# Hybrid transformer block with dilated and top-k attention, gating and SwiGLU feed-forward

A Trainium2 kernel in Tile, and a series of changes to it. Each change is traced through the code, then its result is given.

Each piece of a weight chunk is fetched on SP into a `raw` tile, copied by ScalarE into an F32R high part `whi`, and its residue `wlo` is computed on the Vector engine or GpSimd; `mm3` then sums three products on the PE. Projections are cut into parts in `queue`, and `fill` and `drain` run them between the 36 attention steps, which score, normalise, transpose and multiply two half-heads at a time. Most activations share the 39 slots of tag `k2`, while weights share 5 `raw`, 8 `whi` and 8 `wlo` slots. During attention only the PE is held to code order; Tile places the semaphores and may reorder other ready work, but the tiles of a tag take slots in code order. The gated attention outputs then pass through `w_out`, a feed-forward stage and a final normalisation.

## The inputs

The reference program's inputs, by name, type and shape:

~~~text
x: float32 [1, 512, 1024]
norm_mix: float32 [1, 1024]
w_in: float32 [1, 1024, 4808]
w_up_a: float32 [1, 512, 1024]
w_up_b: float32 [1, 512, 1024]
w_out: float32 [1, 1024, 1024]
norm_ffn: float32 [1, 1024]
w_gate: float32 [1, 1024, 2816]
w_up: float32 [1, 1024, 2816]
w_down: float32 [1, 2816, 1024]
norm_final: float32 [1024]
~~~

## The kernel

This version passes the check below.

~~~python
import math
from contextlib import ExitStack, contextmanager
import numpy as np
import concourse.bass as bass
import concourse.tile as tile
from concourse import mybir
from concourse._compat import with_exitstack
from concourse.masks import make_identity
F32 = mybir.dt.float32
F32R = mybir.dt.float32r
AF = mybir.ActivationFunctionType
ALU = mybir.AluOpType
P = 128
T = 512
D = 1024
KT = D // P
NB = T // P
HD = 64
NH = 8
DFF = 2816
NF = DFF // P
D_IN = 4808
TOPK = 128
EPS = 1e-6
NEG = -1.0e30
LOWEST = -3.0e38
ATTN_SCALE = HD ** -0.5
IDX_SCALE = (64 ** -0.5) * (8 ** -0.5)
QA, KA, VA, QB, KB, VB, QI, KI, WI, GA, GB = (
    0, 512, 1024, 1536, 2048, 2112, 2176, 2688, 2752, 2760, 3784)
@with_exitstack
def hybrid_block(ctx: ExitStack, tc: tile.TileContext, x, norm_mix, w_in, w_up_a, w_up_b, w_out,
                 norm_ffn, w_gate, w_up, w_down, norm_final, c_rope, c_ropeT, c_mask, out):
    nc = tc.nc
    x2 = x.rearrange("b t d -> (b t) d")
    out2 = out.rearrange("b t d -> (b t) d")
    win, wua, wub, wo = w_in[0], w_up_a[0], w_up_b[0], w_out[0]
    wg, wu, wd = w_gate[0], w_up[0], w_down[0]
    const = ctx.enter_context(tc.tile_pool(name="const", bufs=1))
    kp = ctx.enter_context(tc.tile_pool(name="kp", bufs=1))
    small = ctx.enter_context(tc.tile_pool(name="small", bufs=4))
    at_stack = ExitStack()
    wp = ctx.enter_context(tc.tile_pool(name="wp", bufs=1))
    ap = at_stack.enter_context(tc.tile_pool(name="ap", bufs=1))
    levels = {}
    @contextmanager
    def level(n):
        saved = tc.cur_priority
        tc.cur_priority = levels.get(n, 1000000 * n)
        try:
            yield
        finally:
            levels[n] = tc.cur_priority
            tc.cur_priority = saved
    def k2(dt=F32, name="k2"):
        return kp.tile([P, 512], dt, tag="k2", bufs=K2, name=name)
    K2 = 39
    RAW, WB = 5, 8
    NFP = 12
    TKL = 4
    VAB = 3
    LOWB = 1
    PRE = 2
    DV = 0
    LEAD = 8
    GAT = (1, 2, 5)
    UPA = 4
    RES = 4
    NQB = 20
    SW1, SW2 = (0,), (1,)
    SQD = (0, 1)
    WPER = (1, 0, 1)
    NWARM = 12
    W2A = 4
    SPB2 = 2
    PH = (-1,)
    IA, IB, IC = 3, 3, 3
    W2B = 4
    GSX, GSQ = 1, nc.sync
    WB0 = 2
    GTF = 1
    NSB = 2
    SQ = {0: (), 1: (0, 1), 2: (2, 3)}
    GROUPS = ((0,), (1,), (2, 3))
    KLP = 1
    SPA = (3, 3, 2, 1)
    SPB = 3
    TK = (1, 1, 1)
    DVE_T = 99
    MARGIN = 3
    ET = mybir.EngineType
    MENG = {ET.PE, ET.DVE, ET.Activation, ET.Pool}
    RT1, RT2, RT3 = 1, 1, 1
    PLO = [(0, 1)]
    PLOA = (1,)
    YB = 4
    DOTF = 1.0
    ident = const.tile([P, P], F32, name="ident")
    make_identity(nc, ident)
    xs = []
    tc.cur_priority = 1000000
    def load_x(b):
        halves = []
        for h in range(2):
            t = k2(name=f"x_{b}_{h}")
            nc.sync.dma_start(t, x2[b * P:(b + 1) * P, h * 512:(h + 1) * 512])
            halves.append(t)
        return halves
    WMAX = 512
    cnt = [0]
    MAN = [False]
    class Chunk:
        def __init__(self, src, cols, kts=KT, per=2, pool_lo=None):
            self.cols, self.kts, self.per, self.pool_lo = cols, kts, per, pool_lo
            self.n = sum(c for _, c in cols)
            self.sv = src.rearrange("(k p) c -> p k c", p=P)
            self.res, self.pending, self.fetched = [], None, []
        def done(self):
            return len(self.res) == self.kts and self.pending is None
        def view(self, tile_):
            return tile_[:, :self.per * self.n].rearrange("p (a c) -> p a c", a=self.per)
        def fetch(self):
            k0 = len(self.res) + self.per * len(self.fetched)
            raw = self.view(wp.tile([P, WMAX], F32, tag="raw", bufs=RAW, name="raw"))
            o = 0
            for c0, cn in self.cols:
                nc.sync.dma_start(raw[:, :, o:o + cn], self.sv[:, k0:k0 + self.per, c0:c0 + cn])
                o += cn
            self.fetched.append(raw)
        def more(self):
            if self.pending:
                raw, hi, lo = self.pending
                cnt[0] += 1
                who = self.pool_lo or PLO[0]
                eng = nc.gpsimd if who[cnt[0] % len(who)] else nc.vector
                eng.tensor_tensor(lo, raw, hi.bitcast(F32), op=ALU.subtract)
                self.pending = None
                return
            if not self.fetched:
                self.fetch()
            raw = self.fetched.pop(0)
            hi = self.view(wp.tile([P, WMAX], F32R, tag="whi", bufs=WB, name="whi"))
            lo = self.view(wp.tile([P, WMAX], F32R, tag="wlo", bufs=WB, name="wlo"))
            nc.scalar.activation(hi, raw, AF.Copy)
            self.res += [(hi[:, j], lo[:, j]) for j in range(self.per)]
            self.pending = (raw, hi, lo)
        def __getitem__(self, k):
            while k >= len(self.res) or (self.pending and k >= len(self.res) - self.per):
                self.more()
            return self.res[k]
    def chunk(*args, **kw):
        c = Chunk(*args, **kw)
        while not c.done():
            c.more()
        return c
    coming = []
    def ahead():
        while coming and coming[0].done():
            coming.pop(0)
        if coming:
            coming[0].more()
    def stream(*args, **kw):
        c = Chunk(*args, **kw)
        return lambda: c
    def mm3(o, l, r, start, stop):
        nc.tensor.matmul(o, l[0], r[0], start=start, stop=False)
        nc.tensor.matmul(o, l[1], r[0], start=False, stop=False)
        nc.tensor.matmul(o, l[0], r[1], start=False, stop=stop)
    ps = ctx.enter_context(tc.tile_pool(name="ps", bufs=1, space=bass.MemoryType.PSUM))
    def acc(name="acc"):
        return ps.tile([P, 512], F32, tag="acc", bufs=3, name=name)
    def trp(name="tr"):
        return ps.tile([P, 512], F32, tag="tr", bufs=2, name=name)
    def sps(name="s"):
        return ps.tile([P, 512], F32, tag="s", bufs=3, name=name)
    gs = const.tile([16, P], F32, name="gs")
    start = ExitStack()
    start.enter_context(tc.manual_schedule())
    warm = const.tile([P, 1], F32, name="warm")
    nc.scalar.activation(warm, ident[:, 0:1], AF.Sqrt)
    if GSX:
        xs.append(load_x(0))
    GSQ.dma_start(gs[0:8, :], norm_mix.rearrange("o (k p) -> (o k) p", p=P))
    GSQ.dma_start(gs[8:16, :], norm_ffn.rearrange("o (k p) -> (o k) p", p=P))
    if not GSX:
        xs.append(load_x(0))
    W_I1 = Chunk(win, [(QI, 256)], pool_lo=SW1)
    W_I2 = Chunk(win, [(QI + 256, 328)], per=1, pool_lo=SW2)
    for i in range(4):
        W_I1.fetch()
    for b in range(1, NB):
        xs.append(load_x(b))
    W_I2.fetch()
    rope = k2(name="rope").rearrange("p (b s d) -> p b s d", b=NB, s=2)
    nc.sync.dma_start(rope, c_rope)
    ropeT = ap.tile([P, 2, 512], F32, name="ropeT")
    wt = acc("warm")
    for _ in range(NWARM):
        nc.tensor.transpose(wt[:, :P], ident, ident)
    gT = const.tile([P, 16], F32, name="gT")
    def turn_g():
        gp = acc("gp")
        nc.tensor.transpose(gp[:, :16], gs, ident[:16, :16])
        nc.vector.tensor_copy(gT, gp[:, :16])
    if GTF:
        turn_g()
    def rstd_of(v, n, name, r=None, scaled=False):
        q = [small.tile([P, n], F32, tag=f"rstd{i}", name=f"{name}_{i}") for i in range(3)]
        t = small.tile([P, n], F32, tag="rstd_t", name=f"{name}_t")
        nc.scalar.activation(q[0], v, AF.Sqrt)
        nc.vector.reciprocal(q[0], q[0])
        for i, three in ((0, 3.0), (1, 12.0)):
            if n == 1:
                nc.vector.scalar_tensor_tensor(t, q[i], v, q[i], op0=ALU.mult, op1=ALU.mult)
            else:
                nc.vector.tensor_tensor(t, q[i], q[i], op=ALU.mult)
                nc.vector.tensor_tensor(t, t, v, op=ALU.mult)
            nc.vector.scalar_tensor_tensor(q[i + 1], t, three, q[i], op0=ALU.subtract, op1=ALU.mult)
        if scaled:
            return q[2]
        r = const.tile([P, n], F32, name=f"{name}_r") if r is None else r
        nc.vector.tensor_scalar(r, q[2], 0.0625, None, op0=ALU.mult)
        return r
    def mean_sq(s0, s1, n, name):
        v = small.tile([P, n], F32, tag="rstd_v", name=f"{name}_v")
        nc.vector.tensor_scalar(v, s0, 1.0 / D, EPS, op0=ALU.mult, op1=ALU.add)
        nc.vector.scalar_tensor_tensor(v, s1, 1.0 / D, v, op0=ALU.mult, op1=ALU.add)
        return v
    def row_bcast(r, name, alloc, pool=None):
        p_ = alloc("rb")
        for b in range(NB):
            nc.tensor.transpose(p_[:, b * P:(b + 1) * P], r[:, b:b + 1].to_broadcast([P, P]), ident)
        t = pool.tile([P, 512], F32, name=name) if pool else k2(name=name)
        nc.vector.tensor_copy(t, p_)
        return t
    hT = [(k2(F32R, f"hTh{k}"), k2(F32R, f"hTl{k}")) for k in range(KT)]
    rs1 = const.tile([P, NB], F32, name="rs1")
    def turn_x(bs, kk):
        n = len(bs)
        p_ = [alloc("xT") for alloc in ((trp, sps) if kk else (sps, trp))]
        for j in range(4):
            for i, b in enumerate(bs):
                k = kk + j
                nc.tensor.transpose(p_[j % 2][:, (j // 2 * n + i) * P:(j // 2 * n + i + 1) * P],
                                    xs[b][k // 4][:, (k % 4) * P:(k % 4 + 1) * P], ident)
        return p_
    def split_x(p_, bs, kk):
        n = len(bs)
        c = slice(bs[0] * P, (bs[-1] + 1) * P)
        for j in range(4):
            k = kk + j
            hi, lo = hT[k]
            src = p_[j % 2][:, j // 2 * n * P:(j // 2 + 1) * n * P]
            nc.scalar.activation(hi[:, c], src, AF.Copy, scale=gT[:, k:k + 1])
            nc.vector.scalar_tensor_tensor(lo[:, c], src, gT[:, k:k + 1], hi[:, c].bitcast(F32), op0=ALU.mult, op1=ALU.subtract)
            yield
    ssh = const.tile([P, NB, 2], F32, name="ssh")
    def square_x(b):
        for h in range(2):
            jk = ap.tile([P, 512], F32, tag="sm", bufs=4, name="junk")
            if SQD[h]:
                nc.vector.scalar_tensor_tensor(jk, xs[b][h], 1.0, xs[b][h], op0=ALU.mult, op1=ALU.mult, accum_out=ssh[:, b, h:h + 1])
            else:
                nc.scalar.activation(jk, xs[b][h], AF.Square, accum_out=ssh[:, b, h:h + 1])
    queue, later = [], []
    debt = [0.0]
    def defer(n, fn):
        if MAN[0]:
            later.append([n, fn])
        else:
            fn()
    def settle(n=1):
        for _ in range(n):
            for e in later:
                e[0] -= 1
            while any(e[0] <= 0 for e in later):
                i = next(i for i, e in enumerate(later) if e[0] <= 0)
                later.pop(i)[1]()
    def run_part():
        cost, part = queue.pop(0)
        part()
        settle()
        if MAN[0]:
            ahead()
        topk_some(TK[2])
        debt[0] -= cost
    def fill(us):
        debt[0] += us
        with level(3):
            while queue and debt[0] > 0:
                run_part()
        if not queue:
            debt[0] = min(debt[0], 0.0)
    def drain(until=0):
        with level(3):
            while len(queue) > until:
                run_part()
            if not queue:
                settle(9)
        debt[0] = 0.0
    def proj_parts(get_w, n, b, done, alloc=None):
        p_ = []
        def part(k0):
            if k0 == 0:
                p_.append((alloc or acc)("proj"))
            W = get_w()
            for k in range(k0, k0 + 4):
                hi, lo = hT[k]
                mm3(p_[0][:, :n], (hi[:, b * P:(b + 1) * P], lo[:, b * P:(b + 1) * P]), W[k], k == 0, k == KT - 1)
            if k0 + 4 == KT:
                done(p_[0])
        return [(12 * n / 2400, lambda k0=k0: part(k0)) for k0 in (0, 4)]
    def lazily(make):
        got = []
        def get():
            if not got:
                got.append(make())
            return got[0]
        return get
    def rope_to(z, src, nh, b):
        r = rs1[:, b:b + 1]
        s3 = src.rearrange("p (h d) -> p h d", d=HD)
        if nh <= 4:
            t1 = k2(name="t1")
            t1, t2 = t1[:, :nh * HD], t1[:, 256:256 + nh * HD]
        else:
            t1, t2 = k2(name="t1")[:, :nh * HD], k2(name="t2")[:, :nh * HD]
        t13 = t1.rearrange("p (h d) -> p h d", d=HD)
        t23 = t2.rearrange("p (h d) -> p h d", d=HD)
        C = rope[:, b, 0, :].unsqueeze(1).to_broadcast([P, nh, HD])
        Sn = rope[:, b, 1, 0:32].unsqueeze(1).to_broadcast([P, nh, 32])
        Sp = rope[:, b, 1, 32:64].unsqueeze(1).to_broadcast([P, nh, 32])
        nc.vector.scalar_tensor_tensor(t13, s3, r, C, op0=ALU.mult, op1=ALU.mult)
        nc.vector.scalar_tensor_tensor(t23[:, :, 0:32], s3[:, :, 32:64], r, Sn, op0=ALU.mult, op1=ALU.mult)
        nc.vector.scalar_tensor_tensor(t23[:, :, 32:64], s3[:, :, 0:32], r, Sp, op0=ALU.mult, op1=ALU.mult)
        nc.gpsimd.tensor_tensor(z, t1, t2, op=ALU.add)
    HALF = [slice(0, 64), slice(64, 128)]
    HALF = [slice(0, 64), slice(64, 128)]
    def queries(z, name):
        q = [k2(F32R, f"{name}{h}") for h in range(2)]
        for h, r in enumerate(HALF):
            nc.scalar.activation(q[h][r, :], z[r, :], AF.Copy)
        def low():
            for h, r in enumerate(HALF):
                nc.vector.tensor_tensor(q[h][HALF[1 - h], :], z[r, :], q[h][r, :].bitcast(F32), op=ALU.subtract)
        defer(1, low)
        return q
    def key_pair(z, name):
        hi, lo = k2(F32R, name + "h"), k2(F32R, name + "l")
        nc.scalar.activation(hi, z, AF.Copy)
        nc.vector.tensor_tensor(lo, z, hi.bitcast(F32), op=ALU.subtract)
        return (hi, hi), (lo, lo)
    def keys(z, name):
        hi, lo = [[k2(F32R, f"{name}{h}{x}") for h in range(2)] for x in "hl"]
        for h, r in enumerate(HALF):
            nc.scalar.activation(hi[h][r, :], z[r, :], AF.Copy)
            nc.scalar.activation(hi[h][HALF[1 - h], :], z[r, :], AF.Copy)
        def low():
            for h, r in enumerate(HALF):
                (nc.gpsimd if KLP else nc.vector).tensor_tensor(lo[h][r, :], z[r, :], hi[h][r, :].bitcast(F32), op=ALU.subtract)
                nc.scalar.activation(lo[h][HALF[1 - h], :], lo[h][r, :].bitcast(F32), AF.Copy)
        defer(1, low)
        return hi, lo
    def key_twice(z, name):
        hi, lo = k2(F32R, name + "h"), k2(F32R, name + "l")
        r = HALF[0]
        for o in HALF:
            nc.scalar.activation(hi[o, :], z[r, :], AF.Copy)
        def low():
            for o in HALF:
                nc.vector.tensor_tensor(lo[o, :], z[r, :], hi[r, :].bitcast(F32), op=ALU.subtract)
        defer(1, low)
        return (hi, hi), (lo, lo)
    def heads_T(zs, slot, name):
        p_ = acc(name)
        for b in range(NB):
            nc.tensor.transpose(p_[:, b * P:(b + 1) * P], zs[b][:, slot * P:(slot + 1) * P], ident)
        return p_
    def slot_parts(get_w, m, done):
        p_ = []
        def part(k0):
            if k0 == 0:
                p_.append(acc("slot"))
            W = get_w()
            for k in range(k0, k0 + 2):
                mm3(p_[0], (W[k][0][:, m * P:(m + 1) * P], W[k][1][:, m * P:(m + 1) * P]), hT[k], k == 0, k == KT - 1)
            if k0 + 2 == KT:
                done(p_[0])
        return [(6 * 512 / 2400, lambda k0=k0: part(k0)) for k0 in range(0, KT, 2)]
    def rope_T(p_, rows, then):
        raw, sw, z = kp.tile([P, 512], F32, tag="rp", bufs=2, name="raw"), k2(name="sw"), k2(name="z")
        nc.scalar.activation(raw, p_, AF.Copy)
        for i in range(rows // 32):
            o = 32 * (i ^ 1)
            nc.sync.dma_start(sw[32 * i:32 * i + 32, :], raw[o:o + 32, :])
        r = slice(0, rows)
        def straight():
            (nc.vector if RT1 else nc.gpsimd).tensor_tensor(z[r, :], raw[r, :], ropeT[r, 0, :], op=ALU.mult)
        def crossed():
            (nc.vector if RT2 else nc.gpsimd).tensor_tensor(sw[r, :], sw[r, :], ropeT[r, 1, :], op=ALU.mult)
            (nc.vector if RT3 else nc.gpsimd).tensor_tensor(z[r, :], z[r, :], sw[r, :], op=ALU.add)
            defer(1, lambda: then(z))
        defer(1, straight)
        defer(3, crossed)
        return raw
    def idx_parts(res, tiles):
        zs = lazily(lambda: [k2(name=f"z1_{b}") for b in range(2)] + [k2(name=f"z2_{b}") for b in range(NB)])
        z1 = lambda b: zs()[b // 2][:, (b % 2) * 256:(b % 2 + 1) * 256]
        z2 = lambda b: zs()[2 + b][:, :384]
        def done1(p_, b):
            rope_to(z1(b), p_[:, :256], 4, b)
        def done2(p_, b):
            rope_to(z2(b)[:, :320], p_[:, :320], 5, b)
            nc.gpsimd.tensor_copy(z2(b)[:, 320:384], z2(b)[:, 256:320])
            nc.vector.tensor_scalar(tiles[:, b, :], p_[:, 320:328], rs1[:, b:b + 1], IDX_SCALE, op0=ALU.mult, op1=ALU.mult)
        first = [proj_parts(lambda: W_I1, 256, b, lambda p_, b=b: roped.append(lambda: done1(p_, b)), sps if b >= SPB2 else None) for b in range(NB)]
        second = [proj_parts(lambda: W_I2, 328, b, lambda p_, b=b: done2(p_, b)) for b in range(NB)]
        def turn(i, z, slot):
            return [(0.43, lambda: res.__setitem__(i, (queries if i else key_pair)(heads_T([z(b) for b in range(NB)], slot, f"idx{i}"), f"idx{i}")))]
        return (first, second, [turn(1, z1, 0), turn(2, z1, 1)], [turn(0, z2, 2), turn(3, z2, 0), turn(4, z2, 1)])
    def mqa_parts(res):
        ws = [stream(win, [(QB + 256 * c, 256)]) for c in range(2)] + [stream(win, [(KB, 128)], per=4)]
        def done_q(i, p_):
            rope_T(p_, P, lambda z: res.__setitem__(1 + i, queries(z, f"qB{i}")))
        def done_kv(p_):
            kv.append(rope_T(p_, HD, lambda z: res.__setitem__(0, key_twice(z, "kB"))))
        def turn_v():
            t_ = acc("vT")
            for b in range(NB):
                nc.tensor.transpose(t_[:, b * HD:(b + 1) * HD], kv[0][HALF[1], b * P:(b + 1) * P], ident[HALF[1], HALF[1]])
            v = vb()
            for b in range(NB):
                src = t_[:, b * HD:(b + 1) * HD]
                nc.scalar.activation(v[:, b, 0:64], src, AF.Copy, scale=rs1[:, b:b + 1])
                nc.vector.scalar_tensor_tensor(v[:, b, 64:128], src, rs1[:, b:b + 1],
                                               v[:, b, 0:64].bitcast(F32), op0=ALU.mult, op1=ALU.subtract)
        kv = []
        return ([slot_parts(ws[2], 0, done_kv)] +
                [slot_parts(ws[i // 2], i % 2, lambda p_, i=i: done_q(i, p_)) for i in range(4)], [(0.43, turn_v)], ws)
    va = {}
    def va_parts(c):
        get_w = stream(win, [(VA + 256 * c, 256)])
        def done(p_, b):
            for pr in (2 * c, 2 * c + 1):
                if b == 0:
                    va[pr] = ap.tile([P, NB, 2, P], F32R, tag="va", bufs=VAB, name=f"va{pr}")
                src = p_[:, pr % 2 * P:(pr % 2 + 1) * P].rearrange("p (s d) -> p s d", s=2)
                vh, vl = va[pr][:, b, :, 0:64], va[pr][:, b, :, 64:128]
                nc.scalar.activation(vh, src, AF.Copy, scale=rs1[:, b:b + 1])
                defer(1, lambda vl=vl, src=src, vh=vh: nc.vector.scalar_tensor_tensor(
                    vl, src, rs1[:, b:b + 1], vh.bitcast(F32), op0=ALU.mult, op1=ALU.subtract))
        return [proj_parts(get_w, 256, b, lambda p_, b=b: done(p_, b)) for b in range(NB)], get_w
    qkA = {}
    def qka_parts(pr):
        get_w = stream(win, [(QA + P * pr, P), (KA + P * pr, P)])
        qkA[pr] = {}
        def done(m, p_):
            rope_T(p_, P, lambda z: qkA[pr].__setitem__(m, (keys if m else queries)(z, f"qk{m}A{pr}")))
        return [slot_parts(get_w, m, lambda p_, m=m: done(m, p_)) for m in range(2)], get_w
    def gate_parts(base, c, store):
        get_w = stream(win, [(base + c * 256, 256)])
        def part(m, k0, p_):
            if k0 == 0:
                p_.append(acc("gate"))
            W = get_w()
            for k in range(k0, k0 + 2):
                l = (W[k][0][:, m * P:(m + 1) * P], W[k][1][:, m * P:(m + 1) * P])
                mm3(p_[0], l, hT[k], k == 0, k == KT - 1)
            if k0 + 2 == KT:
                t = k2(name="gate")
                nc.vector.tensor_tensor(t, p_[0], rb1[0], op=ALU.mult)
                defer(1, lambda: nc.scalar.activation(t, t, AF.Tanh, scale=0.5))
                store.append(t)
        res = []
        for m in range(2):
            p_ = []
            res.append([(6 * 512 / 2400, lambda m=m, k0=k0, p_=p_: part(m, k0, p_)) for k0 in range(0, KT, 2)])
        return res, get_w
    def flat(*lists):
        return [x for l in lists for x in l]
    def qk(o, q, k, half, b, w):
        qs = slice(b * P, (b + 1) * P)
        return [(o[:, :w], q[half][:, qs], part[half][:, :w]) for part in k]
    def qk_units(units, name):
        tiles = [sps(name) for _ in units]
        mms = [qk(t, q, k, half, b, (b + 1) * P) for t, (q, k, half, b) in zip(tiles, units)]
        for i in range(2):
            for m in mms:
                nc.tensor.matmul(*m[i], start=i == 0, stop=i == 1)
        return tiles
    zero = const.tile([P, P], F32, name="zero")
    nc.gpsimd.memset(zero, 0.0)
    maskb = {0: const.tile([P, P], F32, name="maskb0")}
    nc.gpsimd.affine_select(out=maskb[0], in_=zero, compare_op=ALU.is_ge, fill=NEG, base=0,
                            pattern=[[-1, P]], channel_multiplier=1)
    top, cur = {}, {}
    def topk_ops():
        for r in range(TOPK // 8):
            for b in (3, 2, 1):
                src = score[b] if r == 0 else cur[b]
                yield nc.vector.max(top[b][:, 8 * r:8 * r + 8], src[:, :(b + 1) * P])
            if r < TOPK // 8 - 1:
                for b in (3, 2, 1):
                    w = (b + 1) * P
                    src = score[b] if r == 0 else cur[b]
                    yield nc.vector.match_replace(cur[b][:, :w], top[b][:, 8 * r:8 * r + 8], src[:, :w], LOWEST)
        for b in (3, 2, 1):
            w = (b + 1) * P
            thr = top[b][:, TOPK - 1:TOPK]
            need = small.tile([P, 1], F32, name="need")
            e0 = ap.tile([P, TOPK], F32, tag="e0", bufs=1, name="e0")
            yield nc.vector.tensor_scalar(e0, top[b], thr, None, op0=ALU.is_equal, op1=ALU.add, accum_out=need)
            eq = ap.tile([P, 512], F32, tag="eq", bufs=1, name="eq")[:, :w]
            yield nc.vector.tensor_scalar(eq, score[b][:, :w], thr, None, op0=ALU.is_equal)
            cs = cur[b][:, :w]
            yield nc.vector.tensor_tensor_scan(cs, eq, eq, 0.0, op0=ALU.add, op1=ALU.bypass)
            yield nc.vector.scalar_tensor_tensor(eq, cs, need, eq, op0=ALU.is_le, op1=ALU.mult)
            yield nc.vector.scalar_tensor_tensor(eq, score[b][:, :w], thr, eq, op0=ALU.is_gt, op1=ALU.add)
            yield nc.vector.tensor_scalar(score[b][:, :w], eq, 1.0, -NEG, op0=ALU.subtract, op1=ALU.mult)
            maskb[b] = score[b]
    topk = []
    def topk_some(n):
        with level(TKL):
            for _ in range(n):
                if topk and next(topk[0], None) is None:
                    topk.clear()
    PTW = 3 * 384 + 512
    def pt_view(t, j0, n, c0, c):
        v = bass.AP(tensor=t.tensor, offset=t.offset + j0 * 384 + c0, ap=[t.ap[0], [384, n], [1, c]])
        return v
    class Head:
        def __init__(self, q, k, half, mask, v, store):
            self.q, self.k, self.half, self.mask, self.v, self.store = q, k, half, mask, v, store
            self.ph = self.pl = None
        def softmax(self, p_, b):
            w = (b + 1) * P
            sm = ap.tile([P, 512], F32, tag="sm", bufs=4, name="sm")[:, :w]
            st = small.tile([P, 3], F32, name="st", bufs=8)
            nc.vector.tensor_tensor_reduce(sm, p_[:, :w], self.mask(b), -ATTN_SCALE, 3.0e38, ALU.add, ALU.min, st[:, 0:1])
            nc.scalar.activation(sm, sm, AF.Exp, bias=st[:, 0:1], scale=-1.0, accum_out=st[:, 1:2])
            return sm, st
        def normalise(self, sm, st):
            nc.vector.reciprocal(st[:, 2:3], st[:, 1:2])
            nc.gpsimd.tensor_scalar(sm, sm, st[:, 2:3], 1.0, op0=ALU.mult, op1=ALU.mult)
        def turn(self, sm, b):
            if self.ph is None:
                self.ph = ap.tile([P, PTW], F32R, tag="pth", bufs=2, name="pth")
                self.pl = ap.tile([P, PTW], F32R, tag="ptl", bufs=2, name="ptl")
            t_ = trp("pT")
            for j in range(b + 1):
                nc.tensor.transpose(t_[:, j * P:(j + 1) * P], sm[:, j * P:(j + 1) * P], ident)
            oh = pt_view(self.ph, 0, b + 1, b * P, P)
            ol = pt_view(self.pl, 0, b + 1, b * P, P)
            t3 = t_[:, :(b + 1) * P].rearrange("p (j c) -> p j c", c=P)
            nc.scalar.activation(oh, t3, AF.Copy)
            return lambda: nc.vector.tensor_tensor(ol, t3, oh.bitcast(F32), op=ALU.subtract)
        def values(self):
            y = sps("y")
            for j in range(NB):
                ph, pl = (t[:, j * 512:j * 384 + 512] for t in (self.ph, self.pl))
                v = self.v(j)
                if j == NB - 1:
                    nc.tensor.matmul(y[0:64, j * P:], v[:, 0:64], pl, start=False, stop=False)
                nc.tensor.matmul(y[:, j * P:], v, ph, start=j == 0, stop=j == NB - 1)
                if j < NB - 1:
                    nc.tensor.matmul(y[0:64, j * P:], v[:, 0:64], pl, start=False, stop=False)
            low = ap.tile([64, 512], F32, tag="low", bufs=LOWB, name="low")
            nc.scalar.activation(low, y[64:128, :], AF.Copy)
            to = self.store()
            return lambda: nc.vector.tensor_tensor(to, y[0:64, :], low, op=ALU.add)
    heads = {}
    turning, ready = [], []
    def attn_step(t, make, us):
        units = []
        for half, u in ((0, t), (1, t - 2)):
            if 0 <= u < 32:
                if u % 4 == 0:
                    heads[half] = make(u // 4, half)
                units.append((heads[half], 3 - u % 4))
        with level(2):
            tiles = qk_units([(h.q, h.k, h.half, b) for h, b in units], "sc") if units else []
            new = [(h, *h.softmax(p_, b), b) for (h, b), p_ in zip(units, tiles)]
            topk_some(TK[0])
            late = [h.values() for h in ready]
            ready.clear()
            for h, sm, st, b in turning:
                late.append(h.turn(sm, b))
                if b == 0:
                    ready.append(h)
            for h, sm, st, b in new:
                h.normalise(sm, st)
            for fn in late:
                topk_some(TK[1])
                fn()
            turning[:] = new
        fill(us)
    def split(y):
        yh, yl = k2(F32R, "yh"), k2(F32R, "yl")
        nc.scalar.activation(yh, y, AF.Copy)
        nc.vector.tensor_tensor(yl, y, yh.bitcast(F32), op=ALU.subtract)
        return yh, yl
    def up_tile(W, y, m, p_):
        for k in range(4):
            l = (W[k][0][:, m * P:(m + 1) * P], W[k][1][:, m * P:(m + 1) * P])
            mm3(p_, l, y[k], k == 0, k == 3)
        return p_
    def up_parts(get_w, y, m, j):
        p_ = []
        def part(k0):
            if k0 == 0:
                p_.append(acc("up"))
            W = get_w()
            for k in range(k0, k0 + 2):
                mm3(p_[0], (W[k][0][:, j * P:(j + 1) * P], W[k][1][:, j * P:(j + 1) * P]), y[k], k == 0, k == 3)
            if k0 == 2:
                nc.vector.scalar_tensor_tensor(mA[m], mA[m], 1.0, p_[0], op0=ALU.add, op1=ALU.mult)
        return [(6 * 512 / 2400, lambda k0=k0: part(k0)) for k0 in (0, 2)]
    yA, yB = {}, {}
    mA, mB, mT = [], [], []
    vb = lazily(lambda: ap.tile([P, NB, P], F32R, name="vb"))
    def head_of(pr, half):
        rows = HALF[half]
        def store():
            if half == 0:
                if pr < 4:
                    yA[pr] = kp.tile([P, 512], F32, tag="y", bufs=YB, name=f"A{pr}y")
                else:
                    yB[pr - 4] = ap.tile([P, 512], F32, tag="eq" if pr == 7 else "cur", bufs=1 if pr == 7 else 3, name=f"B{pr}y")
            return (yA[pr] if pr < 4 else yB[pr - 4])[rows, :]
        if pr < 4:
            q, k = qkA[pr][0], qkA[pr][1]
            return Head(q, k, half, lambda b: lc[:, (3 - b) * P:], lambda j: va[pr][:, j, half], store)
        return Head(bT[pr - 3], bT[0], half, lambda b: maskb[b][:, :(b + 1) * P], lambda j: vb()[:, j], store)
    wis = const.tile([P, NB, 8], F32, name="wis")
    idxT, bT = {}, {}
    roped = []
    first, second, turn1, turn2 = idx_parts(idxT, wis)
    (V0, _), (P0, _) = va_parts(0), qka_parts(0)
    def weights(n, limit):
        for _ in range(n):
            if not W_I1.done():
                W_I1.more()
            elif len(W_I2.res) < limit or W_I2.pending:
                W_I2.more()
    def turns(bs):
        return [(lambda kk=kk: turned.append((turn_x(bs, kk), kk))) for kk in (0, 4)]
    turned = []
    for t in turns(GROUPS[0]):
        t()
    if not GTF:
        turn_g()
    for bs, after in zip(GROUPS, GROUPS[1:] + ((),)):
        if bs[0] == 0:
            weights(WB0, 0)
        for p_, kk in turned:
            for _ in split_x(p_, bs, kk):
                weights(WPER[bs[0]], 4 if bs[0] else 0)
        turned.clear()
        todo = turns(after) if after else []
        for b in bs:
            for _, part in first[b]:
                part()
                if todo:
                    todo.pop(0)()
        for b in SQ[bs[0]]:
            square_x(b)
    weights(W2A, 8)
    rstd_of(mean_sq(ssh[:, :, 0], ssh[:, :, 1], NB, "rs1"), NB, "rs1", rs1)
    weights(W2B, 8)
    for f in roped:
        f()
        weights(2, 8)
    start.close()
    pe_order = ExitStack()
    pe_order.enter_context(tc.manual_schedule(engines={mybir.EngineType.PE}))
    nc.sync.dma_start(ropeT, c_ropeT)
    queue += flat(*second[:NSB])
    drain()
    rb1 = [row_bcast(rs1, "rb1", acc)]
    for i in range(2):
        nc.gpsimd.tensor_tensor(ropeT[:, i, :], ropeT[:, i, :], rb1[0], op=ALU.mult)
    queue += flat(turn1[0], *second[NSB:NSB + 1], turn1[1], *second[NSB + 1:], P0[0][:IA], turn2[0], P0[0][IA:IB], turn2[1], P0[0][IB:IC], turn2[2], P0[0][IC:])
    drain()
    lc = ap.tile([P, 512], F32, name="lc")
    nc.sync.dma_start(lc, c_mask)
    queue += flat(P0[1], *V0)
    score = {}
    for b in (3, 2, 1):
        w = (b + 1) * P
        score[b] = sc = ap.tile([P, 512], F32, tag="score", bufs=3, name=f"score{b}")
        sp = k2(name="scorep") if PH[0] >= 0 else None
        for hp in range(4):
            for s, p_ in enumerate(qk_units([(idxT[1 + hp], idxT[0], s, b) for s in range(2)], "dots")):
                h = 2 * hp + s
                rl = ap.tile([P, 512], F32, tag="sm", bufs=4, name="relu")
                nc.scalar.activation(rl[:, :w], p_[:, :w], AF.Relu)
                eng, to = (nc.gpsimd, sp) if h in PH else (nc.vector, sc)
                if h == 0 or h == PH[0]:
                    eng.tensor_scalar(to[:, :w], rl[:, :w], wis[:, b, h:h + 1], 1.0, op0=ALU.mult, op1=ALU.mult)
                else:
                    eng.scalar_tensor_tensor(to[:, :w], rl[:, :w], wis[:, b, h:h + 1], to[:, :w], op0=ALU.mult, op1=ALU.add)
                if sp is not None and h == NH - 1:
                    nc.vector.tensor_tensor(sc[:, :w], sc[:, :w], sp[:, :w], op=ALU.add)
            fill(DOTF)
        nc.gpsimd.affine_select(out=sc[:, b * P:w], in_=sc[:, b * P:w], compare_op=ALU.is_ge, fill=LOWEST, base=0,
                                pattern=[[-1, P]], channel_multiplier=1)
    drain()
    for b in (3, 2, 1):
        top[b] = const.tile([P, TOPK], F32, name=f"top{b}")
        cur[b] = ap.tile([P, 512], F32, tag="cur", bufs=3, name=f"cur{b}")
    topk.append(topk_ops())
    PLO[0] = PLOA
    (P1, w1), (P2, w2), (P3, w3) = [qka_parts(pr) for pr in (1, 2, 3)]
    V1, wv1 = va_parts(1)
    B, TV, (*wq, wkv) = mqa_parts(bT)
    G, wg_ = zip(*[gate_parts(base, c, store) for base, store in ((GA, mA), (GB, mB)) for c in range(4)])
    seq = [flat(*P1), flat(*P2), flat(*P3), B[0], flat(*V1), flat(*B[1:3]), flat(*B[3:], TV)]
    for i, at in enumerate(GAT):
        seq[at] = seq[at] + flat(*G[i])
    queue += flat(*seq)
    order = [c() for c in (w1, w2, w3, wkv, wv1, *wq, *wg_)]
    for g in G[len(GAT):]:
        queue += flat(*g)
    yS = []
    for c in range(UPA):
        get_u = stream(wua, [(c * 256, 256)], kts=4)
        order.append(get_u())
        for j in range(2):
            queue += up_parts(get_u, yS, 2 * c + j, j)
    if UPA:
        def split_a(i):
            return (0.0, lambda: yS.append(split(yA[i])))
        at = len(queue) - 4 * UPA
        for i in range(4):
            queue.insert(at - SPA[i] + i, split_a(i))
        def split_b(i):
            return (0.0, lambda: yBs.append(split(yB[i])))
        at = len(queue) - SPB
        for i in range(3):
            queue.insert(at + i, split_b(i))
    yBs = []
    total = len(queue)
    until = {t: total - queue.index(part) - 1 for t, part in ((3, P1[1][-1]), (7, P2[1][-1]), (11, V1[3][-1]), (15, TV[0]))}
    until = {t: n - MARGIN for t, n in until.items()}
    until[16] = until[15]
    coming += order
    with level(3):
        for _ in range(LEAD):
            ahead()
    drain(total - queue.index(P1[0][PRE]) - 1)
    dv_order = ExitStack()
    if DV:
        dv_order.enter_context(tc.manual_schedule(engines=MENG))
        MAN[0] = True
    else:
        topk_some(999)
    costs = sum(c for c, _ in queue[:len(queue) - until[16]])
    qa = costs / 15.5
    qb = sum(c for c, _ in queue[len(queue) - until[16]:len(queue) - RES]) / NQB
    for t in range(36):
        if t in until and len(queue) > until[t]:
            drain(until[t])
        if t == 16:
            topk_some(999)
        if t == DVE_T:
            dv_order.close()
            MAN[0] = False
        attn_step(t, head_of, qa if t < 16 else qb)
        if t == 34:
            drain(RES)
    with level(2):
        for fn in [h.values() for h in ready]:
            fn()
    drain()
    dv_order.close()
    MAN[0] = False
    pe_order.close()
    tc.cur_priority = 8000000
    PLO[0] = (0, 1)
    x1 = [load_x(b) for b in range(NB)]
    yA = yS or [split(yA[i]) for i in range(4)]
    for c in range(UPA, 4):
        U = chunk(wua, [(c * 256, 256)], kts=4)
        for j in range(2):
            t = mA[2 * c + j]
            u_ = up_tile(U, yA, j, acc("up"))
            nc.vector.scalar_tensor_tensor(t, t, 1.0, u_, op0=ALU.add, op1=ALU.mult)
    yB = yBs + [split(yB[i]) for i in range(len(yBs), 4)]
    for c in range(4):
        U = chunk(wub, [(c * 256, 256)], kts=4)
        us = [acc("up") for j in range(2)]
        for ks in ((0, 1, 2), (3,)):
            for j in range(2):
                for k in ks:
                    mm3(us[j], (U[k][0][:, j * P:(j + 1) * P], U[k][1][:, j * P:(j + 1) * P]), yB[k], k == 0, k == 3)
        for j in range(2):
            m = 2 * c + j
            t, t2, u_ = mA[m], mB[m], us[j]
            nc.vector.scalar_tensor_tensor(t2, t2, 1.0, u_, op0=ALU.add, op1=ALU.mult)
            nc.vector.tensor_tensor(t, t, t2, op=ALU.add)
            hi, lo = k2(F32R, f"mh{m}"), k2(F32R, f"ml{m}")
            nc.scalar.activation(hi, t, AF.Copy)
            nc.vector.tensor_tensor(lo, t, hi.bitcast(F32), op=ALU.subtract)
            mT.append((hi, lo))
    at_stack.close()
    fp = ctx.enter_context(tc.tile_pool(name="fp", bufs=1))
    ssh2 = const.tile([P, NB, 2], F32, name="ssh2")
    XT = (acc, trp)
    h2 = []
    for h in range(2):
        W = chunk(wo, [(512 * h, 512)], per=1)
        po = [alloc("x1") for alloc in ((sps, sps, sps, trp) if h == 0 else (trp, sps, sps, sps))]
        for k in range(KT):
            for b in range(NB):
                mm3(po[b], (mT[k][0][:, b * P:(b + 1) * P], mT[k][1][:, b * P:(b + 1) * P]), W[k], k == 0, k == KT - 1)
        for b in range(NB):
            nc.vector.scalar_tensor_tensor(x1[b][h], po[b], 0.5, x1[b][h], op0=ALU.mult, op1=ALU.add)
        for k in range(4 * h, 4 * h + 4):
            t_ = (XT[h])("x1T")
            for b in range(NB):
                nc.tensor.transpose(t_[:, b * P:(b + 1) * P], x1[b][h][:, (k % 4) * P:(k % 4 + 1) * P], ident)
            hi, lo = k2(F32R, f"h2h{k}"), k2(F32R, f"h2l{k}")
            nc.scalar.activation(hi, t_, AF.Copy, scale=gT[:, 8 + k:9 + k])
            nc.vector.scalar_tensor_tensor(lo, t_, gT[:, 8 + k:9 + k], hi.bitcast(F32), op0=ALU.mult, op1=ALU.subtract)
            h2.append((hi, lo))
        for b in range(NB):
            jk = k2(name="junk")
            nc.scalar.activation(jk, x1[b][h], AF.Square, accum_out=ssh2[:, b, h:h + 1])
    rs2 = rstd_of(mean_sq(ssh2[:, :, 0], ssh2[:, :, 1], NB, "rs2"), NB, "rs2")
    rb2 = row_bcast(rs2, "rb2", trp, fp)
    gF = fp.tile([P, D], F32, name="gF")
    actT = []
    for f in range(0, NF, 2):
        G = []
        W = chunk(wg, [(f * P, 256)])
        for j in range(2):
            p_ = acc("g")
            for k in range(KT):
                mm3(p_, (W[k][0][:, j * P:(j + 1) * P], W[k][1][:, j * P:(j + 1) * P]), h2[k], k == 0, k == KT - 1)
            g = fp.tile([P, 512], F32, tag="g", bufs=3, name="g")
            nc.vector.tensor_tensor(g, p_, rb2, op=ALU.mult)
            nc.scalar.activation(g, g, AF.Silu)
            G.append(g)
        W = chunk(wu, [(f * P, 256)])
        for j in range(2):
            p_ = acc("u")
            for k in range(KT):
                mm3(p_, (W[k][0][:, j * P:(j + 1) * P], W[k][1][:, j * P:(j + 1) * P]), h2[k], k == 0, k == KT - 1)
            u = fp.tile([P, 512], F32, tag="u", bufs=2, name="u")
            nc.vector.tensor_tensor(u, p_, rb2, op=ALU.mult)
            nc.vector.tensor_tensor(u, u, G[j], op=ALU.mult)
            if f < NFP:
                hi, lo = fp.tile([P, 512], F32R, name=f"ah{f + j}"), fp.tile([P, 512], F32R, name=f"al{f + j}")
            else:
                tag = "y" if f + j >= NF - 2 else "rp" if f + j == NF - 3 else "k2"
                hi, lo = [kp.tile([P, 512], F32R, tag=tag, bufs={"y": YB, "rp": 2, "k2": K2}[tag], name=f"a{n}{f + j}") for n in "hl"]
            nc.scalar.activation(hi, u, AF.Copy)
            nc.vector.tensor_tensor(lo, u, hi.bitcast(F32), op=ALU.subtract)
            actT.append((hi, lo))
    nc.sync.dma_start(gF, bass.AP(tensor=norm_final.tensor, offset=norm_final.offset, ap=[[0, P], [1, D]]))
    banks = [trp, trp, sps, sps, sps, acc, acc, acc]
    po = {(b, h): banks[2 * b + h](f"o{b}{h}") for b in range(NB) for h in range(2)}
    LAST = 4
    W = {}
    for f in range(NF):
        for h in range(2):
            W[f, h] = chunk(wd[f * P:(f + 1) * P], [(512 * h, 512)], kts=1, per=1)[0]
        if f < NF - LAST:
            for b in range(NB):
                for h in range(2):
                    mm3(po[b, h], (actT[f][0][:, b * P:(b + 1) * P], actT[f][1][:, b * P:(b + 1) * P]), W[f, h], f == 0, False)
    for i in range(2):
        nc.gpsimd.tensor_scalar(gF[:, i * 512:(i + 1) * 512], gF[:, i * 512:(i + 1) * 512], 0.0625, 1.0, op0=ALU.mult, op1=ALU.mult)
    for b in range(NB):
        v = None
        for h in range(2):
            for f in range(NF - LAST, NF):
                mm3(po[b, h], (actT[f][0][:, b * P:(b + 1) * P], actT[f][1][:, b * P:(b + 1) * P]), W[f, h], False, f == NF - 1)
            o = x1[b][h]
            nc.vector.tensor_tensor(o, po[b, h], o, op=ALU.add)
            ss = small.tile([P, 1], F32, name="ss3")
            jk = fp.tile([P, 512], F32, tag="g", bufs=3, name="jk")
            nc.scalar.activation(jk, o, AF.Square, accum_out=ss)
            nc.gpsimd.tensor_tensor(o, o, gF[:, h * 512:(h + 1) * 512], op=ALU.mult)
            v2 = small.tile([P, 1], F32, name="v3")
            nc.vector.tensor_scalar(v2, ss, 1.0 / D, EPS if v is None else v, op0=ALU.mult, op1=ALU.add)
            v = v2
        rs3 = rstd_of(v, 1, f"rs3_{b}", scaled=True)
        nc.vector.tensor_scalar(x1[b][0], x1[b][0], rs3, None, op0=ALU.mult)
        nc.sync.dma_start(out2[b * P:(b + 1) * P, 0:512], x1[b][0])
        nc.scalar.activation(x1[b][1], x1[b][1], AF.Copy, scale=rs3)
        nc.sync.dma_start(out2[b * P:(b + 1) * P, 512:1024], x1[b][1])
def _constants():
    half = HD // 2
    inv = (10000.0 ** (-np.arange(half) / half)).astype(np.float32)
    ang = np.arange(T, dtype=np.float32)[:, None] * inv[None, :]
    c, s = np.cos(ang.astype(np.float64)), np.sin(ang.astype(np.float64))
    tab = np.stack([np.concatenate([c, c], 1), np.concatenate([-s, s], 1)], 1).astype(np.float32)
    tabT = np.ascontiguousarray(np.tile(tab.transpose(2, 1, 0), (2, 1, 1)))
    tab = np.ascontiguousarray(tab.reshape(NB, P, 2, HD).transpose(1, 0, 2, 3))
    d = 384 + np.arange(P)[:, None] - np.arange(512)[None, :]
    n = (d <= 128).astype(int) + (d % 4 == 0) + (d % 16 == 0)
    n[d < 0] = 0
    mask = np.where(n > 0, np.log(np.maximum(n, 1)) / ATTN_SCALE, NEG).astype(np.float32)
    return tab, tabT, mask
_INS = ['x', 'norm_mix', 'w_in', 'w_up_a', 'w_up_b', 'w_out', 'norm_ffn', 'w_gate', 'w_up', 'w_down', 'norm_final']
_OUTS = [((1, 512, 1024), 'float32')]
def kernel(**inputs):
    import concourse.bacc as _bacc
    from concourse.bass_utils import run_bass_kernel_spmd as _run
    nc = _bacc.Bacc("TRN2", target_bir_lowering=False, num_devices=1)
    arrays, args = {}, []
    c_rope, c_ropeT, c_mask = _constants()
    given = {name: np.ascontiguousarray(inputs[name]) for name in _INS}
    given.update(c_rope=c_rope, c_ropeT=c_ropeT, c_mask=c_mask)
    for name, a in given.items():
        arrays[f"in_{name}"] = a
        args.append(nc.dram_tensor(f"in_{name}", a.shape, mybir.dt.from_np(a.dtype), kind="ExternalInput").ap())
    for i, (shape, dtype) in enumerate(_OUTS):
        args.append(nc.dram_tensor(f"out_{i}", shape, mybir.dt.from_np(np.dtype(dtype)), kind="ExternalOutput").ap())
    with tile.TileContext(nc) as tc:
        hybrid_block(tc, *args)
    r = _run(nc, [arrays], core_ids=[0])
    return r.results[0]["out_0"]
~~~

## The check

Each version is built for the chip and then run in the instruction-level simulator with its race detector on. The run must end, and the outputs must be finite and agree with the reference within bounds. A version can fail by a data race (a PSUM bank conflict among them), a semaphore race, a deadlock, NaN or inf, wrong values, a read of memory that it has not written, or a refusal by the build. The simulator fills memory that was never written with NaN and refuses most reads of bytes that still belong to an earlier tile. Tile gives a tile its slot at its first write; tiles of one tag take their slots in the order in which the code first writes them, while other ready work may be reordered; a deadlock over slots is found when the kernel is built.

## Change 1, to the kernel above

~~~diff
--- before.py
+++ after.py
@@ -63,7 +63,6 @@
     PRE = 2
     DV = 0
     LEAD = 8
-    GAT = (1, 2, 5)
     UPA = 4
     RES = 4
     NQB = 20
@@ -672,7 +671,7 @@
         weights(2, 8)
     start.close()
     pe_order = ExitStack()
-    pe_order.enter_context(tc.manual_schedule(engines={mybir.EngineType.PE}))
+    pe_order.enter_context(tc.manual_schedule(engines={mybir.EngineType.PE, mybir.EngineType.SP}))
     nc.sync.dma_start(ropeT, c_ropeT)
     queue += flat(*second[:NSB])
     drain()
@@ -714,13 +713,14 @@
     V1, wv1 = va_parts(1)
     B, TV, (*wq, wkv) = mqa_parts(bT)
     G, wg_ = zip(*[gate_parts(base, c, store) for base, store in ((GA, mA), (GB, mB)) for c in range(4)])
-    seq = [flat(*P1), flat(*P2), flat(*P3), B[0], flat(*V1), flat(*B[1:3]), flat(*B[3:], TV)]
-    for i, at in enumerate(GAT):
-        seq[at] = seq[at] + flat(*G[i])
-    queue += flat(*seq)
-    order = [c() for c in (w1, w2, w3, wkv, wv1, *wq, *wg_)]
-    for g in G[len(GAT):]:
-        queue += flat(*g)
+    first_half = [(P1, w1), (P2, w2), (G[0], wg_[0]), (P3, w3), (G[1], wg_[1]), (B[:1], wkv), (V1, wv1),
+                  (B[1:3] + [TV], wq[0]), (G[2], wg_[2]), (G[3], wg_[3])]
+    second_half = [(B[3:], wq[1])] + list(zip(G[4:], wg_[4:]))
+    order = []
+    for parts, get in first_half + second_half:
+        queue += flat(*parts)
+        order.append(get())
+    half = len(flat(*[flat(*parts) for parts, _ in first_half]))
     yS = []
     for c in range(UPA):
         get_u = stream(wua, [(c * 256, 256)], kts=4)
@@ -740,9 +740,10 @@
             queue.insert(at + i, split_b(i))
     yBs = []
     total = len(queue)
-    until = {t: total - queue.index(part) - 1 for t, part in ((3, P1[1][-1]), (7, P2[1][-1]), (11, V1[3][-1]), (15, TV[0]))}
+    until = {t: total - queue.index(part) - 1 for t, part in
+             ((3, P1[1][-1]), (7, P2[1][-1]), (11, V1[3][-1]), (15, TV[0]), (23, B[3][-1]), (27, B[4][-1]))}
     until = {t: n - MARGIN for t, n in until.items()}
-    until[16] = until[15]
+    until[16] = total - half
     coming += order
     with level(3):
         for _ in range(LEAD):
~~~

The change interleaves the gate projections with the other parts in a new `queue` order, builds `order` to match, revises the `until` drain points, and adds SP to the engines scheduled in code order. Two things are to be checked: whether every `k2` slot needed before step 16 is freed by work earlier in code order, and whether no SP transfer waits on work needing a later SP transfer.

`hT` and `rb1` hold 17 of the `K2 = 39` slots. Each pair in `qkA` holds 6: 3 end with the scores of step 4pr+3, 3 with those of step 4pr+5. The first half has 77 parts, 3 of them run by `PRE`, so `qa` is about 6.06 against 1.28 per part. `P3` ends in the fill of step 5, `G[1]` in steps 6 and 7, `B[0]` in step 8. At `P3`'s keys, 17, 2 gates, pairs 1 and 2 (12), 2 queries, `z` and 4 key tiles make 38; the first tile of `G[1]` also makes 38. At `B[0]`, 17, 4 gates, 3 of pair 1 and 12 of pairs 2 and 3, then `z`, `hi` and `lo` with `sw` spent, make 39. `B[1]` peaks at 38 and later parts lower. No count passes 39.

On SP, `more()` leaves one unfinished `raw` against five slots, and chunks are consumed one after another, within eight `whi`. Each `sw` slot is in the count above. Every transfer therefore waits only on work written before it, whose own transfers precede it.

Verdict: it passes the check.

Result: the version passed the check.

## Change 2, to the kernel above

~~~diff
--- before.py
+++ after.py
@@ -92,7 +92,7 @@
     MENG = {ET.PE, ET.DVE, ET.Activation, ET.Pool}
     RT1, RT2, RT3 = 1, 1, 1
     PLO = [(0, 1)]
-    PLOA = (1,)
+    PLOA = (1, 0, 1, 1)
     YB = 4
     DOTF = 1.0
     ident = const.tile([P, P], F32, name="ident")
@@ -142,7 +142,7 @@
             hi = self.view(wp.tile([P, WMAX], F32R, tag="whi", bufs=WB, name="whi"))
             lo = self.view(wp.tile([P, WMAX], F32R, tag="wlo", bufs=WB, name="wlo"))
             nc.scalar.activation(hi, raw, AF.Copy)
-            self.res += [(hi[:, j], lo[:, j]) for j in range(self.per)]
+            self.res += [(raw.bitcast(F32R)[:, j], lo[:, j]) for j in range(self.per)]
             self.pending = (raw, hi, lo)
         def __getitem__(self, k):
             while k >= len(self.res) or (self.pending and k >= len(self.res) - self.per):
@@ -349,16 +349,15 @@
         hi, lo = k2(F32R, name + "h"), k2(F32R, name + "l")
         nc.scalar.activation(hi, z, AF.Copy)
         nc.vector.tensor_tensor(lo, z, hi.bitcast(F32), op=ALU.subtract)
-        return (hi, hi), (lo, lo)
+        return (hi, hi), lo
     def keys(z, name):
-        hi, lo = [[k2(F32R, f"{name}{h}{x}") for h in range(2)] for x in "hl"]
+        hi, lo = [k2(F32R, f"{name}{h}") for h in range(2)], k2(F32R, name + "l")
         for h, r in enumerate(HALF):
             nc.scalar.activation(hi[h][r, :], z[r, :], AF.Copy)
             nc.scalar.activation(hi[h][HALF[1 - h], :], z[r, :], AF.Copy)
         def low():
             for h, r in enumerate(HALF):
-                (nc.gpsimd if KLP else nc.vector).tensor_tensor(lo[h][r, :], z[r, :], hi[h][r, :].bitcast(F32), op=ALU.subtract)
-                nc.scalar.activation(lo[h][HALF[1 - h], :], lo[h][r, :].bitcast(F32), AF.Copy)
+                (nc.gpsimd if KLP else nc.vector).tensor_tensor(lo[r, :], z[r, :], hi[h][r, :].bitcast(F32), op=ALU.subtract)
         defer(1, low)
         return hi, lo
     def key_twice(z, name):
@@ -370,7 +369,7 @@
             for o in HALF:
                 nc.vector.tensor_tensor(lo[o, :], z[r, :], hi[r, :].bitcast(F32), op=ALU.subtract)
         defer(1, low)
-        return (hi, hi), (lo, lo)
+        return (hi, hi), lo
     def heads_T(zs, slot, name):
         p_ = acc(name)
         for b in range(NB):
@@ -479,8 +478,9 @@
     def flat(*lists):
         return [x for l in lists for x in l]
     def qk(o, q, k, half, b, w):
+        r = HALF[half]
         qs = slice(b * P, (b + 1) * P)
-        return [(o[:, :w], q[half][:, qs], part[half][:, :w]) for part in k]
+        return [(o[:, :w], q[half][:, qs], k[0][half][:, :w]), (o[:, :w], q[half][r, qs], k[1][r, :w])]
     def qk_units(units, name):
         tiles = [sps(name) for _ in units]
         mms = [qk(t, q, k, half, b, (b + 1) * P) for t, (q, k, half, b) in zip(tiles, units)]
~~~

The change feeds matmuls `raw` bitcast to F32R instead of `hi`, keeps one low key tile contracted over 64 rows, and alternates the engines computing weight residues. Two things are to be checked: whether `RAW` slots suffice for every `raw` tile that must stay live until its last matmul, and whether the PE reads unrounded `raw` as the same value that `lo` was computed against.

Before the block loop, four calls of `W_I1.fetch()` and one of `W_I2.fetch()` fill all `RAW` = 5 slots. `res` now hands `raw` itself to the matmuls, so `W_I1`'s four tiles stay live through `first[3]`, and `W_I2`'s first through `second[3]`. In group `(2, 3)`, `split_x` calls `weights(1, 4)` after each `k`. The first two calls copy and subtract `W_I2`'s first tile; the third, after `k = 2`, fetches a sixth `raw`.

`start` enters `tc.manual_schedule()` with no engine named, so all engines keep code order. The ScalarE copy of the sixth tile waits for its fetch, and the `hT` copies for `k = 3` onward stand behind it. `first[2]` needs `hT[3]` and `first[3]` follows it, so no `W_I1` slot is released: the fetch waits on itself.

`W_I2`, with `per=1`, would also need eight live `raw` tiles against five slots, but the sixth fetch is met first. At the second place, `lo` is still `raw` minus `hi`, and no printed line makes the PE's reading of `raw` equal `hi`. The build stops before that matters.

Verdict: it deadlocks.

Result: the version deadlocked.

~~~text
DeadlockException: Deadlock detected!
Tile raw_316 (needed by I-317, InstDMACopy from kernel.py::127) is waiting for a slot of tag 'raw' (without tag= or offset=, a tile's tag is its name) of pool 'wp' (bufs=5); all of that tag's slots are held by raw_109, raw_89, raw_91, raw_93, raw_95.
If the tiles on a line above must be live at the same time, raise bufs= for their tag or give some of them another tag.
  line 921, in kernel: with tile.TileContext(nc) as tc:
~~~

## Change 3, on top of change 1

~~~diff
--- before.py
+++ after.py
@@ -279,8 +279,7 @@
         cost, part = queue.pop(0)
         part()
         settle()
-        if MAN[0]:
-            ahead()
+        ahead()
         topk_some(TK[2])
         debt[0] -= cost
     def fill(us):
~~~

The change makes `run_part` call `ahead()` after every part, so weight chunks in `coming` are prepared early even while `MAN[0]` is false. Two things are to be checked: whether `whi` and `wlo` slots taken early never block a chunk that the PE needs sooner, and whether a `raw` fetch waiting on SP never holds back a `sw` transfer on which its own slot's release depends.

`order` is appended in the same loop as `queue`, so `coming` holds chunks in the order of use. A full chunk takes eight `more()` calls for four `whi` slots, and eight parts read it; `LEAD` completes `w1`. The eight calls of `P1` then complete `w2`, and so on. With parts 5 to 8 freeing one old tile each, 6 slots are live at most; `V1`, whose last two parts free its four tiles, reaches 7. `TV` adds one call, after which the next chunk starts one call sooner and 7 are live. In `G[7]`, with four splits calling `ahead()` too, the two-tile `wua` chunks bring 7. The second `up_parts` part brings the last tile of the fourth: 8 of `WB = 8`. `wlo` follows the same pattern one call later.

Each chunk is complete before its own parts, so only `ahead()` leaves a `raw` unfinished: one tile against five slots. Its release needs a ScalarE copy, a GpSimd subtraction, and weight slots freed by parts already written. Any `sw` copy those parts depend on precedes the fetch on SP. No fetch stands before a transfer that frees its slot.

Verdict: it passes the check.

Result: the version passed the check.

## Change 4, on top of change 1

~~~diff
--- before.py
+++ after.py
@@ -740,10 +740,9 @@
             queue.insert(at + i, split_b(i))
     yBs = []
     total = len(queue)
-    until = {t: total - queue.index(part) - 1 for t, part in
-             ((3, P1[1][-1]), (7, P2[1][-1]), (11, V1[3][-1]), (15, TV[0]), (23, B[3][-1]), (27, B[4][-1]))}
+    until = {t: total - queue.index(part) - 1 for t, part in ((3, P1[1][-1]), (7, P2[1][-1]), (11, V1[3][-1]), (15, TV[0]))}
     until = {t: n - MARGIN for t, n in until.items()}
-    until[16] = total - half
+    until[16] = until[15]
     coming += order
     with level(3):
         for _ in range(LEAD):
~~~

The change removes the drain points at steps 23 and 27 and sets `until[16]` back to `until[15]`, so `qa` falls and more parts run in later steps. Two things are to be checked: whether `bT[3]` and `bT[4]` are filled before `head_of` reads them at steps 24 and 28, and whether `k2` slots taken by the shifted parts are freed by work earlier in code order.

`until[16]` now covers `TV[0]` and three parts, 64 in all, so `qa` is about 4.98 against 1.28 per part. The drain at step 11 runs up to part 55, and 76 parts are done after step 15. `qb` is 4.22, about three parts per step. `B[3]`, parts 78 to 81, ends in the fill of step 17; `B[4]`, parts 82 to 85, ends in step 18. `head_of` reads `bT[3]` at step 24 and `bT[4]` at step 28, so both entries exist.

Of 39 `k2` slots, `hT` and `rb1` hold 17. `P3`'s keys come in step 7, after its scores free half of pair 1: 35 at the peak. `B[0]` in step 10 peaks at 36. `B[2]` in step 12 finds 17, 4 gates, 3 of pair 2, 6 of pair 3, 2 keys and 2 queries, 34; `z` and two queries make 37. The gate tile of step 24 has 17, 8, 5, and 7 of `bT`, again 37. Each count uses only frees written earlier, so every shifted part gets its slots.

Verdict: it passes the check.

Result: the version passed the check.

## Change 5, on top of change 4

~~~diff
--- before.py
+++ after.py
@@ -63,6 +63,7 @@
     PRE = 2
     DV = 0
     LEAD = 8
+    GAT = (1, 2, 5)
     UPA = 4
     RES = 4
     NQB = 20
@@ -671,7 +672,7 @@
         weights(2, 8)
     start.close()
     pe_order = ExitStack()
-    pe_order.enter_context(tc.manual_schedule(engines={mybir.EngineType.PE, mybir.EngineType.SP}))
+    pe_order.enter_context(tc.manual_schedule(engines={mybir.EngineType.PE}))
     nc.sync.dma_start(ropeT, c_ropeT)
     queue += flat(*second[:NSB])
     drain()
~~~

The change restores the now unused `GAT` constant and removes SP from the engines scheduled in code order, leaving only PE there. Two things are to be checked: whether reordered SP transfers still let every `raw` and `sw` tile obtain its slot before the PE needs it, and whether the PE's fixed order over the regrouped `queue` never waits on a `k2` slot released later.

`pe_order` now names only the PE, so SP may take any ready transfer, and `GAT` is read by no line. Tiles of a tag still take slots in code order. `__getitem__` finishes a pending residue before returning its tile, so at most one `raw` is unfinished in code order against five slots; copy and subtraction need only the weight slots, of which one chunk holds four of eight. `sw` is written before `z` and the split tiles, and dies at the add in `crossed`. The earliest unfinished transfer can therefore always start, whatever SP takes around it.

For `k2`, `hT` and `rb1` hold 17 of 39. With `qa` about 4.98, `P3`'s keys fall in step 7 at 35, `B[0]` in step 10 at 36, and `B[2]` in step 12 at 37: 17, 4 gates, 9 of pairs 2 and 3, 4 of `bT`, `z` and two new queries. `B[4]` in step 18 reaches 36; the gate tile of step 24 reaches 37. All frees counted are matmuls, splits or the add in `crossed`, written before, so the PE's fixed order never waits on a later release.

Verdict: it passes the check.

Result: the version passed the check.

## Change 6, to the kernel above

~~~diff
--- before.py
+++ after.py
@@ -92,7 +92,7 @@
     MENG = {ET.PE, ET.DVE, ET.Activation, ET.Pool}
     RT1, RT2, RT3 = 1, 1, 1
     PLO = [(0, 1)]
-    PLOA = (1,)
+    PLOA = (1, 0, 1, 1)
     YB = 4
     DOTF = 1.0
     ident = const.tile([P, P], F32, name="ident")
@@ -349,16 +349,15 @@
         hi, lo = k2(F32R, name + "h"), k2(F32R, name + "l")
         nc.scalar.activation(hi, z, AF.Copy)
         nc.vector.tensor_tensor(lo, z, hi.bitcast(F32), op=ALU.subtract)
-        return (hi, hi), (lo, lo)
+        return (hi, hi), lo
     def keys(z, name):
-        hi, lo = [[k2(F32R, f"{name}{h}{x}") for h in range(2)] for x in "hl"]
+        hi, lo = [k2(F32R, f"{name}{h}") for h in range(2)], k2(F32R, name + "l")
         for h, r in enumerate(HALF):
             nc.scalar.activation(hi[h][r, :], z[r, :], AF.Copy)
             nc.scalar.activation(hi[h][HALF[1 - h], :], z[r, :], AF.Copy)
         def low():
             for h, r in enumerate(HALF):
-                (nc.gpsimd if KLP else nc.vector).tensor_tensor(lo[h][r, :], z[r, :], hi[h][r, :].bitcast(F32), op=ALU.subtract)
-                nc.scalar.activation(lo[h][HALF[1 - h], :], lo[h][r, :].bitcast(F32), AF.Copy)
+                (nc.gpsimd if KLP else nc.vector).tensor_tensor(lo[r, :], z[r, :], hi[h][r, :].bitcast(F32), op=ALU.subtract)
         defer(1, low)
         return hi, lo
     def key_twice(z, name):
@@ -370,7 +369,7 @@
             for o in HALF:
                 nc.vector.tensor_tensor(lo[o, :], z[r, :], hi[r, :].bitcast(F32), op=ALU.subtract)
         defer(1, low)
-        return (hi, hi), (lo, lo)
+        return (hi, hi), lo
     def heads_T(zs, slot, name):
         p_ = acc(name)
         for b in range(NB):
@@ -479,8 +478,9 @@
     def flat(*lists):
         return [x for l in lists for x in l]
     def qk(o, q, k, half, b, w):
+        r = HALF[half]
         qs = slice(b * P, (b + 1) * P)
-        return [(o[:, :w], q[half][:, qs], part[half][:, :w]) for part in k]
+        return [(o[:, :w], q[half][:, qs], k[0][half][:, :w]), (o[:, :w], q[half][r, qs], k[1][r, :w])]
     def qk_units(units, name):
         tiles = [sps(name) for _ in units]
         mms = [qk(t, q, k, half, b, (b + 1) * P) for t, (q, k, half, b) in zip(tiles, units)]
~~~

The change keeps one low key tile, contracts it over 64 rows with the high query rows alone, and alternates the engines computing weight residues. Two things are to be checked: whether `key_pair`, `keys` and `key_twice` all place in `lo[r]` the residue matching `q[half][r]`, and whether scores without the low-query by low-key product stay within bounds, the top-k selection included.

`qk` now reads `k[1][r, :w]` with `r = HALF[half]`. `keys` writes `lo[r, :]` for both halves, each from `z[r, :]` minus `hi[h][r, :]`, the head whose high query is in `q[half][r]`. `key_twice` writes the residue of rows 0 to 63 into both halves. `key_pair` subtracts all 128 rows of a `z` whose key columns `idx_parts` copied from 256:320 to 320:384, so both halves hold that key. All 128 rows are written before use. Both operands start at row 0 or 64, which the Trainium skill's "TensorE: Matmul & The Clock Gate" lists as tile starts, and the two units write different `sps` tiles.

The first matmul still spans 128 rows: high query by high key plus low query by high key. The second adds high query by low key. The missing term is a product of two rounding residues, the second-order product that `mm3` already leaves out of every projection feeding these scores and the top-k. The engine choice in `PLOA` leaves the subtraction unchanged, and `keys` takes one fewer `k2` slot.

Verdict: it passes the check.

Result: the version passed the check.

## Change 7, to the kernel above

~~~diff
--- before.py
+++ after.py
@@ -672,7 +672,7 @@
         weights(2, 8)
     start.close()
     pe_order = ExitStack()
-    pe_order.enter_context(tc.manual_schedule(engines={mybir.EngineType.PE}))
+    pe_order.enter_context(tc.manual_schedule(engines={mybir.EngineType.PE, mybir.EngineType.SP}))
     nc.sync.dma_start(ropeT, c_ropeT)
     queue += flat(*second[:NSB])
     drain()
~~~

The change adds SP to the engines scheduled in code order, so the weight fetches, `sw` copies and mask loads issue as written. Two things are to be checked: whether each `raw` fetch waits only for slots released without a later SP transfer, and whether each `sw` copy can get its `k2` slot before the PE work that depends on SP transfers queued behind it.

In code order `__getitem__` leaves no residue behind and `more()` at most one, so one `raw` is unfinished against five slots. Its release needs a ScalarE copy, a subtraction and a weight slot from earlier matmuls, none of them waiting on a later transfer.

For `sw`, `hT` and `rb1` hold 17 of 39 `k2` slots. `B[0]`, in step 8, finds 36 and takes `sw` as the 37th. `B[4]`, the last part list with a `sw`, ends in step 14 and finds 17, 6 gates, 6 of pair 3 and 8 of `bT`: 37. `sw` is the 38th and `z` the 39th. `sw` dies at the add, `q[0]` takes its place, and `q[1]` waits until the scores of step 15 free three tiles of pair 3. Before those scores the PE runs `TV` and three parts of `G[3]`, and SP fetches their three `raw` tiles; none needs `k2` or `q[1]`. ScalarE and Vector are not held to code order, so other copies pass `q[1]`. Step 15 is reached and the slot comes free.

Verdict: it passes the check.

Result: the version passed the check.

## Change 8, on top of change 7

~~~diff
--- before.py
+++ after.py
@@ -280,8 +280,7 @@
         cost, part = queue.pop(0)
         part()
         settle()
-        if MAN[0]:
-            ahead()
+        ahead()
         topk_some(TK[2])
         debt[0] -= cost
     def fill(us):
~~~

The change makes `run_part` call `ahead()` after every part, so chunks in `coming` are prepared early while PE and SP follow code order. Two things are to be checked: whether `order` agrees with the sequence of `queue`, gates placed by `GAT` included, closely enough that eight `whi` and `wlo` slots suffice, and whether early `raw` fetches on SP never block a needed `sw` copy.

`order` lists `w1, w2, w3, wkv`, but `GAT` puts `G[0]` between `P2` and `P3`. A full chunk takes eight `more()` calls and four `whi` slots; `wkv`, with `per=4`, takes two. `LEAD` completes `w1`, `P1`'s eight calls complete `w2`, and `P2`'s eight complete `w3`, as `w1`'s tiles are spent. In `G[0]` the parts themselves fetch `wg_[0]` while `ahead()` works on `wkv`. The `whi` writes become `wg_[0]` tile 0, `wkv` tile 0, `wg_[0]` tiles 1 and 2, `wkv` tile 1, `wg_[0]` tile 3.

`w3`'s four and the first four of these hold all eight slots. `wkv` tile 1 waits, and `wg_[0]` tile 3 behind it in the tag. The PE stops at `G[0]`'s fourth part, which reads tile 3. Behind that part stand `G[0]`'s second half, `P3` and `B[0]`, the only work that frees the eight.

At the second place, the uncopied `raw` tiles of `wkv` tile 1, `wg_[0]` tile 3 and `wv1`'s first three then fill all five slots, so the next fetch waits too. No `sw` copy begins the circle.

Verdict: it deadlocks.

Result: the version deadlocked.

~~~text
DeadlockException: Deadlock detected!
Tile whi_1602 (needed by I-1604, InstActivation from kernel.py::144) is waiting for a slot of tag 'whi' (without tag= or offset=, a tile's tag is its name) of pool 'wp' (bufs=8); all of that tag's slots are held by whi_1393, whi_1412, whi_1449, whi_1492, whi_1528, whi_1540, whi_1545, whi_1590.
Tile raw_1714 (needed by I-1715, InstDMACopy from kernel.py::127) is waiting for a slot of tag 'raw' (without tag= or offset=, a tile's tag is its name) of pool 'wp' (bufs=5); all of that tag's slots are held by raw_1600, raw_1605, raw_1628, raw_1646, raw_1696.
If the tiles on a line above must be live at the same time, raise bufs= for their tag or give some of them another tag.
  line 920, in kernel: with tile.TileContext(nc) as tc:
~~~
